# Hybrid layer with gated linear attention, differential attention and a gated merge

A Trainium2 kernel in Tile, and a series of changes to it. Each change is traced through the code, then its result is given.

The kernel streams weight halves through the `raw`, `hi` and `lo` tiles of `wpool`, splitting each into a rounded high part and a remainder, and `token_major` and `channel_major` multiply them with a split operand (`xh`, `xl` for the input) in three matmuls per block of 128. `take` keeps the emission of halves `AHEAD` of their use. The side work (constants, forget gate, linear-attention scores, differential heads) is written as generators in `tasks`, and `pump(n)` advances the first `n` of them, one by default, within the token-major weight groups and between the channel-major ones. Large tiles share 32 slots of tag `u`, scratch tiles share eight of tag `t2`, and PSUM has four banks each for `mm` and `bg`. Reads, writes and slot releases are ordered by tile dependencies recorded in the order in which the code is traced, so the pump schedule decides which version of a tile a reader sees.

## The inputs

The reference program's inputs, by name, type and shape:

~~~text
x: float32 [1, 256, 2048]
pre_norm_g: float32 [1, 2048]
post_norm_g: float32 [1, 2048]
w_in: float32 [1, 2048, 18448]
gla_gk_w2: float32 [1, 16, 1024]
gla_gk_b: float32 [1, 1024]
gla_norm_g: float32 [1, 512]
diff_lambda: float32 [1, 4, 64]
diff_norm_g: float32 [1, 128]
w_branch_a: float32 [1, 2048, 2048]
w_branch_b: float32 [1, 2048, 2048]
w_out: float32 [1, 2048, 2048]
~~~

## The kernel

This version passes the check below.

~~~python
from contextlib import ExitStack
import concourse.bass as bass
from concourse import mybir
from concourse._compat import with_exitstack
F32 = mybir.dt.float32
F32R = mybir.dt.float32r
BF16 = mybir.dt.bfloat16
U8 = mybir.dt.uint8
AF = mybir.ActivationFunctionType
ALU = mybir.AluOpType
AX = mybir.AxisListType
P = 128
D = 2048
S = 256
KT = D // P
EPS = 1e-6
LAM_INIT = 0.2
LEVELS = (1, 2, 4, 8, 16, 32, 64)
VG = (416, 416, 416, 416, 400)
RANK = 16
AHEAD = 4
WARM = 11
def chunk_plan():
    plan = []
    at = 0
    for g, n in enumerate(VG):
        lr = RANK if g == 0 else 0
        plan.append((f"v{g}", "tok", "w_in", ([(6144, RANK)] if lr else []) + [(2048 + at, n - lr if lr else n)]))
        at += n - lr
    for hf in range(2):
        for name, base in (("k", 1024), ("q", 0)):
            for c in range(4):
                plan.append((f"{name}{hf}{c}", "chan", "w_in", [(base + 512 * hf + P * c, P)]))
    for g in range(4):
        plan.append((f"ag{g}", "tok", "w_in", [(4096 + 512 * g, 512)]))
    o = 6144 + RANK
    def heads(g):
        plan.append((f"dv{g}", "tok", "w_in", [(o + 4096 + 512 * g, 512)]))
        plan.append((f"bg{g}", "tok", "w_in", [(o + 6144 + 512 * g, 512)]))
        for pair in range(2):
            for n, name in enumerate(("dq", "dk")):
                for c in (2 * pair, 2 * pair + 1):
                    plan.append((f"{name}{g}{c}", "chan", "w_in", [(o + 2048 * n + 512 * g + P * c, P)]))
    def gate(br, f):
        plan.append((f"m{br}{f}", "chan", "w_in", [(o + 8192 + 2048 * br + P * f, P)]))
    def branch(br, f):
        plan.append((f"y{br}{f}", "chan", ("w_branch_a", "w_branch_b")[br], [(P * f, P)]))
    heads(0)
    heads(1)
    for f in range(KT):
        gate(0, f)
        branch(0, f)
    heads(2)
    heads(3)
    for f in range(KT):
        gate(1, f)
    for f in range(KT):
        branch(1, f)
    for g in range(4):
        plan.append((f"o{g}", "tok", "w_out", [(512 * g, 512)]))
    return plan
@with_exitstack
def hybrid_kernel(ctx: ExitStack, tc, xt, xn, preg, postg, w, w2, gkb, glag, lamv, diffg, ident_d, causal_d, lmask_d, out):
    nc = tc.nc
    pe, act, dve, pool, sp = nc.tensor, nc.scalar, nc.vector, nc.gpsimd, nc.sync
    const = ctx.enter_context(tc.tile_pool(name="const", bufs=1))
    wpool = ctx.enter_context(tc.tile_pool(name="wpool", bufs=3))
    big = ctx.enter_context(tc.tile_pool(name="big", bufs=32))
    small = ctx.enter_context(tc.tile_pool(name="small", bufs=2))
    psum = ctx.enter_context(tc.tile_pool(name="psum", bufs=4, space=bass.MemoryType.PSUM))
    count = [0]
    def u(shape, name, dtype=F32):
        count[0] += 1
        return big.tile(shape, dtype, tag="u", name=f"{name}_{count[0]}")
    def sm(shape, name, dtype=F32, bufs=2):
        count[0] += 1
        return small.tile(shape, dtype, tag=name, name=f"{name}_{count[0]}", bufs=bufs)
    def t2(shape, name):
        count[0] += 1
        return small.tile(shape, F32, tag="t2", name=f"{name}_{count[0]}", bufs=8)
    def ps(tag):
        count[0] += 1
        return psum.tile([P, 512], F32, tag=tag, name=f"{tag}_{count[0]}")
    def f32(ap):
        return ap.bitcast(F32)
    plan = chunk_plan()
    halves = []
    off = 0
    for key, kind, _, cols in plan:
        n = sum(c for _, c in cols)
        size = (4 if kind == "tok" else KT) * n
        for _ in range(KT // 4 if kind == "tok" else 1):
            halves += [(key, off, size, 0), (key, off, size, 1)]
            off += size * P
    ready = {}
    emitted = [0]
    raws = {}
    def emit_half():
        j = emitted[0]
        emitted[0] += 1
        key, at, size, h = halves[j]
        if h == 0:
            raws[at] = wpool.tile([P, 2048], F32, tag="raw", name=f"raw_{at}")
        raw = raws[at]
        src = w[at : at + P * size].rearrange("(p n) -> p n", p=P)
        n = size // 2
        fine = 2 if j == 0 else 1
        if h == 0:
            if j < 8:
                load_x(j)
            for a, b in ((0, n // 2), (n // 2, n), (n, size)) if j == 0 else ((0, n), (n, size)) if j < 8 else ((0, size),):
                i = sp.dma_start(raw[:, a:b], src[:, a:b])
                if j < 8:
                    tc.keep_in_program_order(i)
            if j < 8:
                load_x(j + 1)
        if j < 8:
            prep_x(2 * j)
            if j:
                prep_x(2 * j + 1)
        if key == "o3" and j + 1 < len(halves):
            hi_t, lo_t = u([P, 1024], "keep", F32R), u([P, 1024], "keep", F32R)
        else:
            hi_t = wpool.tile([P, 1024], F32R, tag="hi", name=f"hi_{j}")
            lo_t = wpool.tile([P, 1024], F32R, tag="lo", name=f"lo_{j}")
        for i in range(fine):
            a, b = n * i // fine, n * (i + 1) // fine
            r = raw[:, n * h + a : n * h + b]
            act.activation(hi_t[:, a:b], r, AF.Copy)
            dve.tensor_tensor(out=lo_t[:, a:b], in0=r, in1=f32(hi_t[:, a:b]), op=ALU.subtract)
            if j == 0 and i == 0:
                prep_x(1)
        ready[j] = (key, hi_t, lo_t)
    used = [0]
    def take(key):
        j = used[0]
        used[0] += 1
        while emitted[0] < min(j + 1 + AHEAD, len(halves)):
            emit_half()
        name, hi, lo = ready.pop(j)
        assert name == key, (name, key)
        return hi, lo
    xh = [u([P, 4, S], "xh", F32R) for _ in range(4)]
    xl = [u([P, 4, S], "xl", F32R) for _ in range(4)]
    preg_s = const.tile([P, KT], F32, name="preg_s")
    pool.dma_start(preg_s, preg)
    act.preload_act_table_set("natural_log_exp_and_others")
    xraw = [u([P, 4, S], "xraw") for _ in range(4)]
    def load_x(i):
        tc.keep_in_program_order(sp.dma_start(xraw[i // 2][:, 2 * (i % 2) : 2 * (i % 2) + 2, :], xt[:, 2 * i : 2 * i + 2, :]))
    def prep_x(kt):
        i, j = kt // 4, kt % 4
        src = xraw[i][:, j, :]
        g = preg_s[:, kt : kt + 1]
        hi = xh[i][:, j, :]
        act.activation(hi, src, AF.Copy, scale=g)
        dve.scalar_tensor_tensor(out=xl[i][:, j, :], in0=src, scalar=g, in1=f32(hi), op0=ALU.mult, op1=ALU.subtract)
    ssum = t2([P, 512], "ssum")
    def square_x(i):
        src = xraw[i // 2][:, 2 * (i % 2) : 2 * (i % 2) + 2, :].rearrange("p a t -> p (a t)")
        t = t2([P, 512], "xsq") if i else ssum
        act.activation(t, src, AF.Square)
        if i:
            pool.tensor_tensor(out=ssum, in0=ssum, in1=t, op=ALU.add)
    ident = const.tile([P, P], F32, name="ident")
    causal = const.tile([P, 3, P], F32, name="causal")
    lmask = const.tile([P, len(LEVELS) + 2, S], U8, name="lmask")
    w2_raw = u([P, 1024], "w2_raw")
    w2_s = u([P, 1024], "w2_s", F32R)
    pool.memset(w2_raw, 0.0)
    gkb_s = const.tile([P, 8], F32, name="gkb_s")
    glag_s = const.tile([P, 4], F32, name="glag_s")
    diffg_s = const.tile([P, 1], F32, name="diffg_s")
    lam_s = sm([P, 4, 64], "lam_s", bufs=1)
    def load_constants():
        for i in range(4):
            tc.keep_in_program_order(sp.dma_start(w2_raw[32 * i : 32 * i + RANK, :], w2))
        tc.keep_in_program_order(sp.dma_start(ident, ident_d))
        for t, src in ((gkb_s, gkb), (glag_s, glag), (diffg_s, diffg), (causal, causal_d)):
            tc.keep_in_program_order(sp.dma_start(t, src))
        tc.keep_in_program_order(sp.dma_start(lam_s, lamv.partition_broadcast(P)))
        yield
        for n in range(0, len(LEVELS) + 2, 4):
            m = min(4, len(LEVELS) + 2 - n)
            t = u([P, 4, S], "lmask")
            tc.keep_in_program_order(sp.dma_start(t[:, :m, :], lmask_d[:, n : n + m, :]))
            pool.tensor_copy(lmask[:, n : n + m, :], t[:, :m, :])
            yield
    ones = const.tile([P, P], F32, name="ones")
    dve.memset(ones, 1.0)
    warm = ps("bg")
    for _ in range(WARM):
        pe.matmul(warm[:, :P], ones, ones, start=True, stop=True)
    rstd = const.tile([P, 2], F32, name="rstd")
    half_rstd = const.tile([P, 2], F32, name="half_rstd")
    rstd_bc = const.tile([P, S], F32, name="rstd_bc")
    neg_lam = const.tile([P, 1], F32, name="neg_lam")
    neg_half = const.tile([P, 8], F32, name="neg_half")
    pool.memset(neg_half, -0.5)
    def rsqrt(dst, src):
        pool.tensor_tensor(out=dst, in0=src, in1=neg_half[:, : src.free_size()], op=ALU.pow)
    def norm():
        bank = ps("bg")
        for b in range(2):
            for i in range(2):
                c = S * i + P * b
                pe.matmul(bank[:, 2 * b : 2 * b + 2], ssum[:, c : c + P], ones[:, :2], start=i == 0, stop=i == 1)
        tot = sm([P, 2], "ssq2", bufs=1)
        dve.tensor_scalar(out=tot, in0=bank[:, :4].rearrange("p (b i) -> p b i", b=2)[:, :, 0], scalar1=1.0 / D, scalar2=EPS, op0=ALU.mult, op1=ALU.add)
        rsqrt(rstd, tot)
        dve.tensor_scalar(out=half_rstd, in0=rstd, scalar1=0.5, scalar2=None, op0=ALU.mult)
    def norm_row():
        bank = ps("bg")
        for b in range(2):
            diag = sm([P, P], "diag")
            dve.tensor_scalar(out=diag, in0=ident, scalar1=rstd[:, b : b + 1], scalar2=None, op0=ALU.mult)
            pe.matmul(bank[:, P * b : P * b + P], ones, diag, start=True, stop=True)
        dve.tensor_copy(rstd_bc, bank[:, :S])
    def lam():
        prod = sm([P, 2, 64], "lamp", bufs=1)
        for i in range(2):
            dve.tensor_tensor(out=prod[:, i, :], in0=lam_s[:, 2 * i, :], in1=lam_s[:, 2 * i + 1, :], op=ALU.mult)
        dots = sm([P, 2], "lamd", bufs=1)
        dve.tensor_reduce(out=dots, in_=prod, op=ALU.add, axis=AX.X)
        act.activation(dots, dots, AF.Exp)
        dve.tensor_scalar(out=neg_lam, in0=dots[:, 1:2], scalar1=dots[:, 0:1], scalar2=-LAM_INIT, op0=ALU.subtract, op1=ALU.add)
        dve.tensor_scalar(out=diffg_s, in0=diffg_s, scalar1=1.0 - LAM_INIT, scalar2=None, op0=ALU.mult)
    def x_ops(kt):
        return xh[kt // 4][:, kt % 4, :], xl[kt // 4][:, kt % 4, :]
    tasks = []
    DONE = object()
    latest = [None]
    def pump(n=1):
        with tc.issue_after(latest[0]):
            for task in tasks[:n]:
                if next(task, DONE) is DONE:
                    tasks.remove(task)
    def product(out, pairs, first, last):
        for n, (lhs, rhs) in enumerate(pairs):
            i = pe.matmul(out, lhs, rhs, start=first and n == 0, stop=last and n == len(pairs) - 1)
        return i.ins
    def token_major(key, n, ops, step=1):
        banks = [ps("mm"), ps("mm")]
        for q in range(8):
            hi, lo = take(key)
            for j in range(2):
                kt = 2 * q + j
                wh, wl = hi[:, n * j : n * j + n], lo[:, n * j : n * j + n]
                ah, al = ops(kt)
                for b in range(2):
                    t = slice(P * b, P * b + P)
                    latest[0] = product(banks[b][:, :n], ((ah[:, t], wh), (ah[:, t], wl), (al[:, t], wh)), kt == 0, kt == KT - 1)
            if q % 2:
                pump(step)
        return banks
    def channel_major(key, ops):
        o = ps("mm")[:, :S]
        for h in range(2):
            hi, lo = take(key)
            for j in range(8):
                kt = 8 * h + j
                wh, wl = hi[:, P * j : P * j + P], lo[:, P * j : P * j + P]
                ah, al = ops(kt)
                latest[0] = product(o, ((wh, ah), (wh, al), (wl, ah)), kt == 0, kt == KT - 1)
        return o
    def gate(bank, b, dst):
        t = t2([P, 512], "tanh")
        act.activation(t, bank, AF.Tanh, scale=half_rstd[:, b : b + 1])
        dve.scalar_tensor_tensor(out=dst, in0=t, scalar=1.0, in1=bank, op0=ALU.add, op1=ALU.mult)
    def split_out(bank, hi, lo, gain):
        act.activation(hi, bank, AF.Copy, scale=gain)
        dve.scalar_tensor_tensor(out=lo, in0=bank, scalar=gain, in1=f32(hi), op0=ALU.mult, op1=ALU.subtract)
    vh = [u([P, 2, 512], "vh", F32R) for _ in range(4)]
    vl = [u([P, 2, 512], "vl", F32R) for _ in range(4)]
    lr = u([P, 2, P], "lr")
    pool.memset(lr, 0.0)
    gp = [u([P, 2, 4, P], "gp") for _ in range(2)]
    ones_r = const.tile([P, P], F32R, name="ones_r")
    act.activation(ones_r, ones, AF.Copy)
    def forget_gate():
        bank = ps("bg")
        for b in range(2):
            pe.transpose(bank[:, P * b : P * b + P], lr[:, b, :], ident)
        top = t2([P, 512], "lrh").bitcast(F32R)
        lrt = sm([P, S], "lrt", F32R, bufs=1)
        act.activation(top[:, :S], bank[:, :S], AF.Copy)
        for i in (0, 64):
            act.activation(lrt[i : i + 32, :], bank[i : i + 32, :S], AF.Copy)
            r = slice(i + 32, i + 64)
            dve.tensor_tensor(out=lrt[r, :], in0=bank[r, :S], in1=f32(top[r, :S]), op=ALU.subtract)
        top = u([P, 1024], "w2h", F32R)
        r = slice(64, P)
        act.activation(w2_s[:64, :], w2_raw[:64, :], AF.Copy)
        act.activation(top[r, :], w2_raw[r, :], AF.Copy)
        dve.tensor_tensor(out=w2_s[r, :], in0=w2_raw[r, :], in1=f32(top[r, :]), op=ALU.subtract)
        yield
        for hf in range(2):
            for c in range(2):
                bank = ps("bg")
                for i in range(2):
                    ct = 4 * hf + 2 * c + i
                    o = bank[:, S * i : S * i + S]
                    pe.matmul(o, w2_s[:, P * ct : P * ct + P], lrt, start=True, stop=True)
                for i in range(2):
                    ct = 4 * hf + 2 * c + i
                    act.activation(gp[hf][:, :, 2 * c + i, :], bank[:, S * i : S * i + S].rearrange("p (b t) -> p b t", b=2), AF.Identity, bias=gkb_s[:, ct : ct + 1])
            yield
        e = [u([P, 1024], "e") for _ in range(2)]
        z = [t.rearrange("p b c t -> p (b c t)") for t in gp]
        for hf in range(2):
            act.activation(e[hf], z[hf], AF.Abs)
            yield
            act.activation(e[hf], e[hf], AF.Exp, scale=-1.0)
            yield
        for hf in range(2):
            act.activation(e[hf], e[hf], AF.Ln, bias=1.0)
        for hf in range(2):
            yield
            dve.scalar_tensor_tensor(out=z[hf], in0=z[hf], scalar=0.0, in1=e[hf], op0=ALU.min, op1=ALU.subtract)
    def evacuate(start, banks, n, lo):
        c0 = start
        while lo < n:
            h, c = c0 // 512, c0 % 512
            m = min(n - lo, 512 - c)
            for b in range(2):
                src, r = banks[b][:, lo : lo + m], rstd[:, b : b + 1]
                hi = vh[h][:, b, c : c + m]
                act.activation(hi, src, AF.Copy, scale=r)
                dve.scalar_tensor_tensor(out=vl[h][:, b, c : c + m], in0=src, scalar=r, in1=f32(hi), op0=ALU.mult, op1=ALU.subtract)
            lo += m
            c0 += m
    def first_group(banks):
        for i in range(8):
            square_x(i)
            if i == 3:
                yield
        yield
        norm()
        for b in range(2):
            for i in range(4):
                act.activation(lr[:, b, 32 * i : 32 * i + RANK], banks[b][:, :RANK], AF.Copy, scale=rstd[:, b : b + 1])
        evacuate(0, banks, VG[0], RANK)
        yield
    start = VG[0] - RANK
    for g, n in enumerate(VG):
        banks = token_major(f"v{g}", n, x_ops)
        if g == 0:
            tasks.append(first_group(banks))
            tasks.append(load_constants())
            continue
        evacuate(start, banks, n, 0)
        start += n
        if g == 2:
            with tc.issue_after(latest[0]):
                norm_row()
            lam()
            tasks.append(forget_gate())
    att = [None, None]
    def view(t, off, *dims):
        base = t[:, 0:1] if len(t.shape) == 2 else t.rearrange("p a b c -> p (a b c)")[:, 0:1]
        return bass.AP(base.tensor, base.offset + off, [list(base.ap[0])] + [list(d) for d in dims])
    def gla_scores(hf, q, k):
        pre = gp[hf]
        suf = u([P, 2, 4, P], "suf")
        aall = u([P, 3, 2, P], "att")
        a = aall[:, :2]
        ah, al = u([P, 3, 2, P], "ath", F32R), u([P, 3, 2, P], "atl", F32R)
        att[hf] = ah, al
        flat3 = "p a h t -> p (a h t)"
        es, eh, el = aall.rearrange(flat3), ah.rearrange(flat3), al.rearrange(flat3)
        pairs = "p (g i t) -> p g i t"
        def add_pairs(dst, src, n):
            dst = dst.rearrange("p (g t) -> p g t", t=n)
            src = src.rearrange(pairs, i=2, t=n)
            pool.tensor_tensor(out=dst, in0=src[:, :, 0, :], in1=src[:, :, 1, :], op=ALU.add)
        pool.tensor_tensor(out=suf, in0=q, in1=k, op=ALU.mult)
        add_pairs(es[:, :512], suf.rearrange("p b c t -> p (b c t)"), P)
        pool.memset(suf, 0.0)
        yield
        for n, m in enumerate(LEVELS):
            segs = 256 // m
            late = ((512 - m, 2), (2 * m, segs), (1, m))
            early = ((512 + m, 2), (2 * m, segs), (1, m))
            xq = t2([P, 512], "xq")
            xqv = xq.rearrange("p (b s m) -> p b s m", b=2, m=m)
            if m > 1:
                xk = t2([P, 512], "xk")
                xkv = view(xk, 0, (m, 2), (2 * m, segs), (1, m))
            act.activation(xqv, view(pre, m, *late), AF.Exp, scale=1.0 / 16.0)
            dve.tensor_tensor(out=xqv, in0=xqv, in1=view(q, m, *late), op=ALU.mult)
            if m == 1:
                pool.tensor_tensor(out=xqv, in0=xqv, in1=view(k, 0, *early), op=ALU.mult)
                add_pairs(es[:, 512:], xq, 64)
                act.activation(eh, es, AF.Copy)
                dve.tensor_tensor(out=el, in0=es, in1=f32(eh), op=ALU.subtract)
                pool.memset(a, 0.0)
            else:
                act.activation(xkv, view(suf, 0, *early), AF.Exp, scale=1.0 / 16.0)
                dve.tensor_tensor(out=xkv, in0=xkv, in1=view(k, 0, *early), op=ALU.mult)
            dve.tensor_tensor(out=view(suf, 0, *early), in0=view(suf, 0, *early), in1=view(pre, 2 * m - 1, (513 - 2 * m, 2), (2 * m, segs), (0, m)), op=ALU.add)
            dve.tensor_tensor(out=view(pre, m, *late), in0=view(pre, m, *late), in1=view(pre, m - 1, (513, 2), (2 * m, segs), (0, m)), op=ALU.add)
            yield
            bank = ps("bg")
            if m == 1:
                yield
                full = ps("bg")
                for o, c in ((full, slice(0, 512)), (bank[:, :S], slice(512, 768))):
                    pe.matmul(o, ones_r, eh[:, c], start=True, stop=False)
                    pe.matmul(o, ones_r, el[:, c], start=False, stop=True)
                dve.copy_predicated(a.rearrange("p b h t -> p (b h t)"), lmask[:, 7:9, :].rearrange("p a t -> p (a t)"), full)
            else:
                for h in range(2):
                    o = bank[:, :S].rearrange("p (b h t) -> p b h t", b=2, h=2)[:, :, h, :]
                    for i in range(2):
                        c = 2 * h + i
                        pe.matmul(o, xk[:, P * c : P * c + P], xq.rearrange("p (b c t) -> p b c t", b=2, c=4)[:, :, c, :], start=i == 0, stop=i == 1)
            dims = ((256 - m, 2), (2 * m, P // m), (1, m))
            dve.copy_predicated(view(aall, m, *dims), lmask[:, n, :].rearrange("p (b s m) -> p b s m", b=2, m=m), bank[:, :S].rearrange("p (b s m) -> p b s m", b=2, m=m))
            yield
        xq = t2([P, 512], "xq")
        xk = t2([P, 512], "xk")
        flat = "p c t -> p (c t)"
        act.activation(xq, pre[:, 1].rearrange(flat), AF.Exp, scale=1.0 / 16.0)
        dve.tensor_tensor(out=xq, in0=xq, in1=q[:, 1].rearrange(flat), op=ALU.mult)
        act.activation(xk, suf[:, 0].rearrange(flat), AF.Exp, scale=1.0 / 16.0)
        dve.tensor_tensor(out=xk, in0=xk, in1=k[:, 0].rearrange(flat), op=ALU.mult)
        yield
        bank = ps("bg")
        for h in range(2):
            for i in range(2):
                c = slice(P * (2 * h + i), P * (2 * h + i) + P)
                pe.matmul(bank[:, P * h : P * h + P], xk[:, c], xq[:, c], start=i == 0, stop=i == 1)
        act.activation(aall[:, 2].rearrange(flat), bank[:, :S], AF.Copy)
        act.activation(ah, aall, AF.Copy)
        dve.tensor_tensor(out=al, in0=aall, in1=f32(ah), op=ALU.subtract)
        yield
    for hf in range(2):
        ts = {}
        for name in ("k", "q"):
            ts[name] = u([P, 2, 4, P], name)
            for c in range(4):
                o = channel_major(f"{name}{hf}{c}", x_ops).rearrange("p (b t) -> p b t", b=2)
                bc = rstd_bc.rearrange("p (b t) -> p b t", b=2)
                if name == "k":
                    dve.tensor_tensor(out=ts[name][:, :, c, :], in0=o, in1=bc, op=ALU.mult)
                else:
                    dve.scalar_tensor_tensor(out=ts[name][:, :, c, :], in0=o, scalar=1.0 / 16.0, in1=bc, op0=ALU.mult, op1=ALU.mult)
                pump(1)
        tasks.append(gla_scores(hf, ts["q"], ts["k"]))
    oah = [u([P, 2, 2, S], "oah", F32R) for _ in range(4)]
    oal = [u([P, 2, 2, S], "oal", F32R) for _ in range(4)]
    def gla_out(hf, gates):
        og = []
        for h in range(2):
            (ah, al), xh_, xl_ = att[hf], vh[2 * hf + h], vl[2 * hf + h]
            banks = [ps("bg"), ps("bg")]
            trio = lambda i, b: ((ah[:, i, h, :], xh_[:, b, :]), (ah[:, i, h, :], xl_[:, b, :]), (al[:, i, h, :], xh_[:, b, :]))
            product(banks[0], trio(0, 0), True, True)
            product(banks[1], trio(2, 0), True, False)
            product(banks[1], trio(1, 1), False, True)
            ssq = sm([P, 2], "gssq")
            junk = sm([P, 512], "junk", BF16, bufs=1)
            for b in range(2):
                act.activation(junk, banks[b], AF.Square, accum_out=ssq[:, b : b + 1])
            dve.tensor_scalar(out=ssq, in0=ssq, scalar1=1.0 / 512.0, scalar2=EPS, op0=ALU.mult, op1=ALU.add)
            rsqrt(ssq, ssq)
            dve.tensor_tensor(out=ssq, in0=ssq, in1=half_rstd, op=ALU.mult)
            o = gates[h]
            for b in range(2):
                dve.scalar_tensor_tensor(out=o[:, b, :], in0=banks[b], scalar=ssq[:, b : b + 1], in1=o[:, b, :], op0=ALU.mult, op1=ALU.mult)
            og.append(o)
            yield
        for j in range(4):
            bank = ps("bg")
            for h in range(2):
                for b in range(2):
                    pe.transpose(bank[:, P * (2 * h + b) : P * (2 * h + b) + P], og[h][:, b, P * j : P * j + P], ident)
            i = 2 * hf + j // 2
            hi = oah[i][:, j % 2].rearrange("p h t -> p (h t)")
            lo = oal[i][:, j % 2].rearrange("p h t -> p (h t)")
            split_out(bank, hi, lo, glag_s[:, j : j + 1])
            if j % 2:
                yield
    gates = []
    for g in range(4):
        banks = token_major(f"ag{g}", 512, x_ops)
        t = u([P, 2, 512], "ua")
        for b in range(2):
            gate(banks[b], b, t[:, b, :])
        gates.append(t)
        if g % 2:
            tasks.append(gla_out(g // 2, gates[g - 1 :]))
    obh, obl = [], []
    def diff_split(tq, tk, q2, kh, kl):
        for m in range(2):
            own, other = slice(64 * m, 64 * m + 64), slice(64 - 64 * m, P - 64 * m)
            act.activation(q2[own, m], tq[own], AF.Copy)
            dve.tensor_tensor(out=q2[other, m], in0=tq[own], in1=f32(q2[own, m]), op=ALU.subtract)
            act.activation(kh[own, m], tk[own], AF.Copy)
            act.activation(kh[other, m], tk[own], AF.Copy)
            dve.tensor_tensor(out=kl[own], in0=tk[own], in1=f32(kh[own, m]), op=ALU.subtract)
        yield
    def diff_pair(g, pair, q2, kh, kl, vv, uu):
        oh, ol = obh[g], obl[g]
        cm = causal.rearrange("p a t -> p (a t)")
        cuts = ((0, P), (P, 3 * P))
        yield
        for h in (2 * pair, 2 * pair + 1):
            i2 = h % 2
            prob = [t2([P, 384], f"prob{m}") for m in range(2)]
            mx = sm([P, 4], "mx", bufs=3)
            z = sm([P, 4], "z", bufs=3)
            banks = [ps("bg"), ps("bg")]
            for b in range(2):
                lo, up = cuts[b]
                t, n = slice(P * b, P * b + P), up - lo
                for m in range(2):
                    pe.matmul(banks[m][:, lo:up], q2[:, m, i2, t], kh[:, m, i2, :n], start=True, stop=False)
                for m in range(2):
                    r = slice(64 * m, 64 * m + 64)
                    pe.matmul(banks[m][:, lo:up], q2[r, m, i2, t], kl[r, i2, :n], start=False, stop=True)
            for m in range(2):
                for b in range(2):
                    lo, up = cuts[b]
                    dve.tensor_tensor_reduce(out=prob[m][:, lo:up], in0=banks[m][:, lo:up], in1=cm[:, lo:up], scale=1.0, scalar=-3e38, op0=ALU.add, op1=ALU.max, accum_out=mx[:, 2 * m + b : 2 * m + b + 1])
            dve.tensor_scalar(out=mx, in0=mx, scalar1=-0.125, scalar2=None, op0=ALU.mult)
            for m in range(2):
                for b in range(2):
                    lo, up = cuts[b]
                    i = 2 * m + b
                    act.activation(prob[m][:, lo:up], prob[m][:, lo:up], AF.Exp, scale=0.125, bias=mx[:, i : i + 1], accum_out=z[:, i : i + 1])
            yield
            c = sm([P, 2], "c", bufs=2)
            dve.reciprocal(out=c, in_=z[:, 2:4])
            dve.scalar_tensor_tensor(out=c, in0=z[:, 0:2], scalar=neg_lam, in1=c, op0=ALU.mult, op1=ALU.mult)
            for b in range(2):
                lo, up = cuts[b]
                dve.scalar_tensor_tensor(out=prob[0][:, lo:up], in0=prob[1][:, lo:up], scalar=c[:, b : b + 1], in1=prob[0][:, lo:up], op0=ALU.mult, op1=ALU.add)
            yield
            bank = ps("bg")
            for i in range(3):
                pe.transpose(bank[:, P * i : P * i + P], prob[0][:, P * i : P * i + P], ident)
            wt = t2([P, 384], "wt")
            act.activation(wt, bank[:, :384], AF.Copy)
            yield
            if h % 2 == 0:
                og = t2([P, 2, 2, P], "ogb")
            bank = ps("bg")
            hv = slice(P * h, P * h + P)
            pe.matmul(bank[:, :P], wt[:, :P], vv[:, 0, hv], start=True, stop=True)
            pe.matmul(bank[:, P : 2 * P], wt[:, P : 2 * P], vv[:, 0, hv], start=True, stop=False)
            pe.matmul(bank[:, P : 2 * P], wt[:, 2 * P :], vv[:, 1, hv], start=False, stop=True)
            ssq = sm([P, 2], "dssq", bufs=2)
            junk = sm([P, P], "junkd", BF16, bufs=1)
            for b in range(2):
                act.activation(junk, bank[:, P * b : P * b + P], AF.Square, accum_out=ssq[:, b : b + 1])
            e = sm([P, 2], "de", bufs=2)
            dve.scalar_tensor_tensor(out=e, in0=z[:, 0:2], scalar=EPS, in1=z[:, 0:2], op0=ALU.mult, op1=ALU.mult)
            dve.scalar_tensor_tensor(out=e, in0=ssq, scalar=1.0 / 128.0, in1=e, op0=ALU.mult, op1=ALU.add)
            rsqrt(e, e)
            dve.tensor_tensor(out=e, in0=e, in1=half_rstd, op=ALU.mult)
            for b in range(2):
                dve.scalar_tensor_tensor(out=og[:, h % 2, b, :], in0=bank[:, P * b : P * b + P], scalar=e[:, b : b + 1], in1=uu[:, b, hv], op0=ALU.mult, op1=ALU.mult)
            yield
        bank = ps("bg")
        for i in range(2):
            for b in range(2):
                pe.transpose(bank[:, P * (2 * i + b) : P * (2 * i + b) + P], og[:, i, b, :], ident)
        hi = oh[:, 2 * pair : 2 * pair + 2, :].rearrange("p h t -> p (h t)")
        lo = ol[:, 2 * pair : 2 * pair + 2, :].rearrange("p h t -> p (h t)")
        split_out(bank, hi, lo, diffg_s)
        yield
    def diff_heads(g):
        banks = token_major(f"dv{g}", 512, x_ops)
        vv = u([P, 2, 512], "dv")
        for b in range(2):
            act.activation(vv[:, b, :], banks[b], AF.Copy, scale=rstd[:, b : b + 1])
        banks = token_major(f"bg{g}", 512, x_ops)
        uu = u([P, 2, 512], "ub")
        for b in range(2):
            gate(banks[b], b, uu[:, b, :])
        obh.append(u([P, 4, S], "obh", F32R))
        obl.append(u([P, 4, S], "obl", F32R))
        for pair in range(2):
            ts = []
            for name in ("dq", "dk"):
                t = t2([P, 2, S], name)
                for c in range(2):
                    o = channel_major(f"{name}{g}{2 * pair + c}", x_ops)
                    dve.tensor_tensor(out=t[:, c, :], in0=o, in1=rstd_bc, op=ALU.mult)
                    pump(1)
                ts.append(t)
            parts = u([P, 2, 2, S], "q2", F32R), u([P, 2, 2, S], "kh", F32R), u([P, 2, S], "kl", F32R)
            tasks.insert(0, diff_split(*ts, *parts))
            tasks.append(diff_pair(g, pair, *parts, vv, uu))
    def a_ops(kt):
        h, j = kt // 4, kt % 4
        i = 2 * (h // 2) + j // 2
        return oah[i][:, j % 2, h % 2, :], oal[i][:, j % 2, h % 2, :]
    def b_ops(kt):
        return obh[kt // 4][:, kt % 4, :], obl[kt // 4][:, kt % 4, :]
    def merge_gate(br, f, dst):
        o = channel_major(f"m{br}{f}", x_ops)
        dve.tensor_tensor(out=dst, in0=o, in1=rstd_bc, op=ALU.mult)
        act.activation(dst, dst, AF.Tanh, scale=0.5)
    diff_heads(0)
    diff_heads(1)
    part = [u([P, 4, S], "part") for _ in range(4)]
    for f in range(KT):
        t = sm([P, S], "mgate", bufs=3)
        merge_gate(0, f, t)
        pump(1)
        o = channel_major(f"y0{f}", a_ops)
        dve.scalar_tensor_tensor(out=part[f // 4][:, f % 4, :], in0=t, scalar=1.0, in1=o, op0=ALU.add, op1=ALU.mult)
        pump(1)
    diff_heads(2)
    diff_heads(3)
    gb = [u([P, 4, S], "gateb") for _ in range(4)]
    for f in range(KT):
        merge_gate(1, f, gb[f // 4][:, f % 4, :])
        pump(2)
    while tasks:
        pump()
    mh = [u([P, 4, S], "mh", F32R) for _ in range(4)]
    ml = [u([P, 4, S], "ml", F32R) for _ in range(4)]
    for f in range(KT):
        o = channel_major(f"y1{f}", b_ops)
        i, j = f // 4, f % 4
        t = gb[i][:, j, :]
        dve.scalar_tensor_tensor(out=t, in0=t, scalar=1.0, in1=o, op0=ALU.add, op1=ALU.mult)
        dve.tensor_tensor(out=t, in0=t, in1=part[i][:, j, :], op=ALU.add)
        hi = mh[i][:, j, :]
        act.activation(hi, t, AF.Copy, scale=0.5)
        dve.scalar_tensor_tensor(out=ml[i][:, j, :], in0=t, scalar=0.5, in1=f32(hi), op0=ALU.mult, op1=ALU.subtract)
    pg = [u([P, 1024], "pg") for _ in range(2)]
    for i in range(2):
        sp.dma_start(pg[i], postg[1024 * i : 1024 * i + 1024].partition_broadcast(P))
    xres = []
    for b in range(2):
        xres.append([])
        for i in range(2):
            t = u([P, 1024], "xres")
            sp.dma_start(t, xn[P * b : P * b + P, 1024 * i : 1024 * i + 1024])
            xres[b].append(t)
    yg = [[u([P, 1024], "yg") for _ in range(2)] for _ in range(2)]
    ssq = sm([P, 2, 5], "ossq", bufs=1)
    def m_ops(kt):
        return mh[kt // 4][:, kt % 4, :], ml[kt // 4][:, kt % 4, :]
    def square(b, bank, n, i):
        junk = sm([P, 512], "junk", BF16, bufs=1)
        act.activation(junk[:, :n], bank, AF.Square, accum_out=ssq[:, b, i : i + 1])
    def gain(b, bank, lo, n):
        c = slice(lo % 1024, lo % 1024 + n)
        dve.tensor_tensor(out=yg[b][lo // 1024][:, c], in0=bank, in1=pg[lo // 1024][:, c], op=ALU.mult)
    def subtotal(b, parts):
        r = sm([P, 1], "or", bufs=2)
        dve.tensor_reduce(out=r, in_=ssq[:, b, :parts], op=ALU.add, axis=AX.X)
        dve.tensor_scalar(out=r, in0=r, scalar1=1.0 / D, scalar2=EPS, op0=ALU.mult, op1=ALU.add)
        return r
    def last_part(b, bank, lo, n, i, r):
        square(b, bank, n, i)
        dve.scalar_tensor_tensor(out=r, in0=ssq[:, b, i : i + 1], scalar=1.0 / D, in1=r, op0=ALU.mult, op1=ALU.add)
        rsqrt(r, r)
        gain(b, bank, lo, n)
        for lo, up, mixed, queue in ((0, 512, False, sp), (512, 1024, False, act), (1024, 1536, False, sp), (1536, 2048, False, act)):
            c = slice(lo % 1024, lo % 1024 + up - lo)
            t, x = yg[b][lo // 1024][:, c], xres[b][lo // 1024][:, c]
            if mixed:
                act.activation(t, t, AF.Copy, scale=r)
                pool.tensor_tensor(out=t, in0=t, in1=x, op=ALU.add)
            else:
                dve.scalar_tensor_tensor(out=t, in0=t, scalar=r, in1=x, op0=ALU.mult, op1=ALU.add)
            queue.dma_start(out[P * b : P * b + P, lo:up], t)
    for g in range(3):
        banks = token_major(f"o{g}", 512, m_ops)
        for b in range(2):
            square(b, banks[b], 512, g)
            gain(b, banks[b], 512 * g, 512)
    bank = ps("mm")
    kept = []
    for q in range(8):
        kept.append(take("o3"))
        for j in range(2):
            wh, wl = (t[:, 512 * j : 512 * j + 512] for t in kept[q])
            ah, al = (t[:, :P] for t in m_ops(2 * q + j))
            product(bank, ((ah, wh), (ah, wl), (al, wh)), q + j == 0, q == 7 and j == 1)
    last_part(0, bank, 1536, 512, 3, subtotal(0, 3))
    for c in range(2):
        bank = ps("mm")
        for kt in range(KT):
            lo = 512 * (kt % 2) + 256 * c
            wh, wl = (t[:, lo : lo + 256] for t in kept[kt // 2])
            ah, al = (t[:, P:] for t in m_ops(kt))
            product(bank[:, :256], ((ah, wh), (ah, wl), (al, wh)), kt == 0, kt == KT - 1)
        if c == 0:
            square(1, bank[:, :256], 256, 3)
            gain(1, bank[:, :256], 1536, 256)
            r = subtotal(1, 4)
        else:
            last_part(1, bank[:, :256], 1792, 256, 4, r)
def kernel(**inputs):
    import numpy as np
    import concourse.bacc as bacc
    import concourse.tile as tile
    from concourse.bass_utils import run_bass_kernel_spmd
    a = {n: np.asarray(x) for n, x in inputs.items()}
    f = np.float32
    flip = lambda t: np.concatenate([t[:P], t[P:][::-1]], axis=0)
    x = flip(a["x"][0])
    mats = {n: a[n][0] for n in ("w_in", "w_branch_a", "w_branch_b", "w_out")}
    pieces = []
    for _, kind, src, cols in chunk_plan():
        m = np.concatenate([mats[src][:, c : c + n] for c, n in cols], axis=1) if len(cols) > 1 else mats[src][:, cols[0][0] : cols[0][0] + cols[0][1]]
        n = m.shape[1]
        t = m.reshape(KT, P, n).transpose(1, 0, 2)
        for q in range(4) if kind == "tok" else (None,):
            s = t if q is None else t[:, 4 * q : 4 * q + 4]
            pieces.append(np.ascontiguousarray(s).reshape(-1))
    w = np.concatenate(pieces)
    i = np.arange(P)
    low = i[None, :] <= i[:, None]
    causal = np.stack([np.where(low, 0.0, -1e30), np.zeros((P, P)), np.where(low.T, 0.0, -1e30)], axis=1).astype(f)
    lmask = np.zeros((P, len(LEVELS) + 2, S), f)
    for n, m in enumerate(LEVELS):
        for b in range(2):
            for c, t in enumerate(t for t in range(P) if (t // m) % 2 == 1 - b):
                ok = i // m == t // m + (1 if b else -1)
                for h in range(2):
                    lmask[:, n, 128 * b + 64 * h + c] = ok
    eye = np.eye(P, dtype=f)
    for r in range(2):
        lmask[:, len(LEVELS) + r] = np.concatenate([eye, eye], axis=1)
    arrays = {
        "xt": np.ascontiguousarray(x.T.reshape(KT, P, S).transpose(1, 0, 2)),
        "xn": np.ascontiguousarray(x),
        "preg": np.ascontiguousarray(a["pre_norm_g"][0].reshape(KT, P).T),
        "postg": np.ascontiguousarray(a["post_norm_g"][0]),
        "w": w,
        "w2": np.ascontiguousarray(a["gla_gk_w2"][0]),
        "gkb": np.ascontiguousarray(a["gla_gk_b"][0].reshape(8, P).T),
        "glag": np.ascontiguousarray(a["gla_norm_g"][0].reshape(4, P).T),
        "lamv": np.ascontiguousarray(a["diff_lambda"][0]),
        "diffg": np.ascontiguousarray(a["diff_norm_g"][0].reshape(P, 1)),
        "ident": np.eye(P, dtype=f),
        "causal": causal,
        "lmask": lmask,
    }
    nc = bacc.Bacc("TRN2", target_bir_lowering=False, num_devices=1)
    args = [nc.dram_tensor(f"in_{n}_dram", v.shape, mybir.dt.from_np(v.dtype), kind="ExternalInput").ap() for n, v in arrays.items()]
    args.append(nc.dram_tensor("out_0_dram", (S, D), F32, kind="ExternalOutput").ap())
    with tile.TileContext(nc) as tc:
        hybrid_kernel(tc, *args)
    r = run_bass_kernel_spmd(nc, [{f"in_{n}_dram": v for n, v in arrays.items()}], core_ids=[0])
    return flip(r.results[0]["out_0_dram"]).reshape(1, S, D)
~~~

## The check

Each version is built for the chip and then run in the instruction-level simulator with its race detector on. The run must end, and the outputs must be finite and agree with the reference within bounds. A version can fail by a data race (a PSUM bank conflict among them), a semaphore race, a deadlock, NaN or inf, wrong values, a read of memory that it has not written, or a refusal by the build. The simulator fills memory that was never written with NaN and refuses most reads of bytes that still belong to an earlier tile. Tile gives a tile its slot at its first write; tiles of one tag take their slots in the order in which the code first writes them, while other ready work may be reordered; a deadlock over slots is found when the kernel is built.

## Change 1, to the kernel above

~~~diff
--- before.py
+++ after.py
@@ -19,7 +19,7 @@
 VG = (416, 416, 416, 416, 400)
 RANK = 16
 AHEAD = 4
-WARM = 11
+WARM = 8
 def chunk_plan():
     plan = []
     at = 0
@@ -147,7 +147,7 @@
     act.preload_act_table_set("natural_log_exp_and_others")
     xraw = [u([P, 4, S], "xraw") for _ in range(4)]
     def load_x(i):
-        tc.keep_in_program_order(sp.dma_start(xraw[i // 2][:, 2 * (i % 2) : 2 * (i % 2) + 2, :], xt[:, 2 * i : 2 * i + 2, :]))
+        sp.dma_start(xraw[i // 2][:, 2 * (i % 2) : 2 * (i % 2) + 2, :], xt[:, 2 * i : 2 * i + 2, :])
     def prep_x(kt):
         i, j = kt // 4, kt % 4
         src = xraw[i][:, j, :]
@@ -174,11 +174,11 @@
     lam_s = sm([P, 4, 64], "lam_s", bufs=1)
     def load_constants():
         for i in range(4):
-            tc.keep_in_program_order(sp.dma_start(w2_raw[32 * i : 32 * i + RANK, :], w2))
-        tc.keep_in_program_order(sp.dma_start(ident, ident_d))
+            sp.dma_start(w2_raw[32 * i : 32 * i + RANK, :], w2)
+        sp.dma_start(ident, ident_d)
         for t, src in ((gkb_s, gkb), (glag_s, glag), (diffg_s, diffg), (causal, causal_d)):
-            tc.keep_in_program_order(sp.dma_start(t, src))
-        tc.keep_in_program_order(sp.dma_start(lam_s, lamv.partition_broadcast(P)))
+            sp.dma_start(t, src)
+        sp.dma_start(lam_s, lamv.partition_broadcast(P))
         yield
         for n in range(0, len(LEVELS) + 2, 4):
             m = min(4, len(LEVELS) + 2 - n)
~~~

The change cuts `WARM` from 11 to 8 and drops `tc.keep_in_program_order` from the `sp` loads in `load_x` and from all loads in `load_constants` except those for `lmask`. Two things are to be checked: whether every reader of `xraw`, `w2_raw`, `ident` and `lam_s` still waits for its load, and whether the still-pinned `raw` and `lmask` loads can always obtain slots.

`load_x(j)` and `load_x(j + 1)` are traced by the even halves in `emit_half`, ahead of the `prep_x` calls that read `xraw`; `square_x` runs only in `first_group`, during v1. `w2_raw` gets its `pool.memset` at setup and then four loads, `ident` and `lam_s` one load each, these loads all in the first pump of v2. `norm_row`, `lam` and `forget_gate` are traced after v2. Each read follows its load on the same tile, so the recorded write-then-read dependency makes it wait, pinned or not.

The pinned loads for j < 8 fill four `raw` tiles through three slots. The fourth needs the first one's slot, which halves 0 and 1 free; their two `hi` and two `lo` tiles fit three slots each without any matmul. Before the `lmask` loads 18 `u` tiles have been written: four each of `xh`, `xl` and `xraw`, `w2_raw`, `lr`, and four of `vh` and `vl`. Three more make 21 of 32. `warm` has no reader, so its matmul count touches no value.

Verdict: it passes the check.

Result: the version passed the check.

## Change 2, to the kernel above

~~~diff
--- before.py
+++ after.py
@@ -109,15 +109,14 @@
             if j < 8:
                 load_x(j)
             for a, b in ((0, n // 2), (n // 2, n), (n, size)) if j == 0 else ((0, n), (n, size)) if j < 8 else ((0, size),):
-                i = sp.dma_start(raw[:, a:b], src[:, a:b])
-                if j < 8:
-                    tc.keep_in_program_order(i)
+                sp.dma_start(raw[:, a:b], src[:, a:b])
             if j < 8:
                 load_x(j + 1)
         if j < 8:
             prep_x(2 * j)
             if j:
                 prep_x(2 * j + 1)
+                square_x(j)
         if key == "o3" and j + 1 < len(halves):
             hi_t, lo_t = u([P, 1024], "keep", F32R), u([P, 1024], "keep", F32R)
         else:
~~~

The change unpins the early `raw` loads and calls `square_x(j)` from `emit_half` for `j` from 1 to 7, leaving `first_group` as it was. Two things are to be checked: whether the loads still fill `raw` and `xraw` in an order their slots can satisfy, and whether `ssum` is already written whenever `pool.tensor_tensor` in `square_x` reads it.

The first eight halves use four `raw` tiles on three slots, each read by two halves. The fourth waits for halves 0 and 1, whose `hi` and `lo` tiles fit three slots each. `load_x` keeps its pin, the four `xraw` tiles sit in 32 `u` slots, and `load_x(1)` is traced in half 0, before half 1 reads those columns. The loads can be satisfied in this order.

`square_x(i)` writes `ssum` alone only for `i` equal to 0; for any other `i` it squares into `xsq` and then runs `pool.tensor_tensor(out=ssum, in0=ssum, in1=t, op=ALU.add)`. The first `take` traces halves 0 to 4, so half 1 calls `square_x(1)` at once. `square_x(0)` is called in `first_group`, which starts at the first pump of v1, after all seven new calls.

The add of half 1 therefore reads `ssum` before anything has written it. On a chip the stray sum would do no harm: `square_x(0)` overwrites `ssum`, and `first_group` adds the other seven parts again before `norm`. The simulator refuses the read.

Verdict: it reads memory that it has not written, or goes out of bounds.

Result: the version read memory that it had not written, or went out of bounds.

~~~text
RuntimeError: Attempt to read data for sbuf tensor ssum_13_85 (id: 19) accessed memory that's uninitialized
~~~

## Change 3, on top of change 1

~~~diff
--- before.py
+++ after.py
@@ -109,15 +109,14 @@
             if j < 8:
                 load_x(j)
             for a, b in ((0, n // 2), (n // 2, n), (n, size)) if j == 0 else ((0, n), (n, size)) if j < 8 else ((0, size),):
-                i = sp.dma_start(raw[:, a:b], src[:, a:b])
-                if j < 8:
-                    tc.keep_in_program_order(i)
+                sp.dma_start(raw[:, a:b], src[:, a:b])
             if j < 8:
                 load_x(j + 1)
         if j < 8:
             prep_x(2 * j)
             if j:
                 prep_x(2 * j + 1)
+                square_x(j)
         if key == "o3" and j + 1 < len(halves):
             hi_t, lo_t = u([P, 1024], "keep", F32R), u([P, 1024], "keep", F32R)
         else:
@@ -130,6 +129,7 @@
             dve.tensor_tensor(out=lo_t[:, a:b], in0=r, in1=f32(hi_t[:, a:b]), op=ALU.subtract)
             if j == 0 and i == 0:
                 prep_x(1)
+                square_x(0)
         ready[j] = (key, hi_t, lo_t)
     used = [0]
     def take(key):
@@ -183,7 +183,7 @@
         for n in range(0, len(LEVELS) + 2, 4):
             m = min(4, len(LEVELS) + 2 - n)
             t = u([P, 4, S], "lmask")
-            tc.keep_in_program_order(sp.dma_start(t[:, :m, :], lmask_d[:, n : n + m, :]))
+            sp.dma_start(t[:, :m, :], lmask_d[:, n : n + m, :])
             pool.tensor_copy(lmask[:, n : n + m, :], t[:, :m, :])
             yield
     ones = const.tile([P, P], F32, name="ones")
@@ -329,32 +329,26 @@
                 dve.scalar_tensor_tensor(out=vl[h][:, b, c : c + m], in0=src, scalar=r, in1=f32(hi), op0=ALU.mult, op1=ALU.subtract)
             lo += m
             c0 += m
-    def first_group(banks):
-        for i in range(8):
-            square_x(i)
-            if i == 3:
-                yield
-        yield
-        norm()
-        for b in range(2):
-            for i in range(4):
-                act.activation(lr[:, b, 32 * i : 32 * i + RANK], banks[b][:, :RANK], AF.Copy, scale=rstd[:, b : b + 1])
-        evacuate(0, banks, VG[0], RANK)
-        yield
-    start = VG[0] - RANK
+    start = 0
     for g, n in enumerate(VG):
+        if g == 1:
+            tasks.append(load_constants())
         banks = token_major(f"v{g}", n, x_ops)
         if g == 0:
-            tasks.append(first_group(banks))
-            tasks.append(load_constants())
-            continue
-        evacuate(start, banks, n, 0)
-        start += n
-        if g == 2:
-            with tc.issue_after(latest[0]):
-                norm_row()
-            lam()
-            tasks.append(forget_gate())
+            norm()
+            for b in range(2):
+                for i in range(4):
+                    act.activation(lr[:, b, 32 * i : 32 * i + RANK], banks[b][:, :RANK], AF.Copy, scale=rstd[:, b : b + 1])
+            evacuate(0, banks, n, RANK)
+            start = n - RANK
+        else:
+            evacuate(start, banks, n, 0)
+            start += n
+            if g == 2:
+                with tc.issue_after(latest[0]):
+                    norm_row()
+                lam()
+                tasks.append(forget_gate())
     att = [None, None]
     def view(t, off, *dims):
         base = t[:, 0:1] if len(t.shape) == 2 else t.rearrange("p a b c -> p (a b c)")[:, 0:1]
@@ -362,12 +356,11 @@
     def gla_scores(hf, q, k):
         pre = gp[hf]
         suf = u([P, 2, 4, P], "suf")
+        pool.memset(suf, 0.0)
         aall = u([P, 3, 2, P], "att")
         a = aall[:, :2]
-        ah, al = u([P, 3, 2, P], "ath", F32R), u([P, 3, 2, P], "atl", F32R)
-        att[hf] = ah, al
-        flat3 = "p a h t -> p (a h t)"
-        es, eh, el = aall.rearrange(flat3), ah.rearrange(flat3), al.rearrange(flat3)
+        pool.memset(a, 0.0)
+        e2, es = u([P, 2, 4, P], "e2"), u([P, 768], "es")
         pairs = "p (g i t) -> p g i t"
         def add_pairs(dst, src, n):
             dst = dst.rearrange("p (g t) -> p g t", t=n)
@@ -391,9 +384,9 @@
             if m == 1:
                 pool.tensor_tensor(out=xqv, in0=xqv, in1=view(k, 0, *early), op=ALU.mult)
                 add_pairs(es[:, 512:], xq, 64)
+                eh, el = u([P, 768], "eh", F32R), u([P, 768], "el", F32R)
                 act.activation(eh, es, AF.Copy)
                 dve.tensor_tensor(out=el, in0=es, in1=f32(eh), op=ALU.subtract)
-                pool.memset(a, 0.0)
             else:
                 act.activation(xkv, view(suf, 0, *early), AF.Exp, scale=1.0 / 16.0)
                 dve.tensor_tensor(out=xkv, in0=xkv, in1=view(k, 0, *early), op=ALU.mult)
@@ -431,6 +424,8 @@
                 c = slice(P * (2 * h + i), P * (2 * h + i) + P)
                 pe.matmul(bank[:, P * h : P * h + P], xk[:, c], xq[:, c], start=i == 0, stop=i == 1)
         act.activation(aall[:, 2].rearrange(flat), bank[:, :S], AF.Copy)
+        ah, al = u([P, 3, 2, P], "ath", F32R), u([P, 3, 2, P], "atl", F32R)
+        att[hf] = ah, al
         act.activation(ah, aall, AF.Copy)
         dve.tensor_tensor(out=al, in0=aall, in1=f32(ah), op=ALU.subtract)
         yield
@@ -491,7 +486,8 @@
         if g % 2:
             tasks.append(gla_out(g // 2, gates[g - 1 :]))
     obh, obl = [], []
-    def diff_split(tq, tk, q2, kh, kl):
+    def diff_split(tq, tk):
+        q2, kh, kl = u([P, 2, 2, S], "q2", F32R), u([P, 2, 2, S], "kh", F32R), u([P, 2, S], "kl", F32R)
         for m in range(2):
             own, other = slice(64 * m, 64 * m + 64), slice(64 - 64 * m, P - 64 * m)
             act.activation(q2[own, m], tq[own], AF.Copy)
@@ -499,11 +495,13 @@
             act.activation(kh[own, m], tk[own], AF.Copy)
             act.activation(kh[other, m], tk[own], AF.Copy)
             dve.tensor_tensor(out=kl[own], in0=tk[own], in1=f32(kh[own, m]), op=ALU.subtract)
-        yield
-    def diff_pair(g, pair, q2, kh, kl, vv, uu):
+        return q2, kh, kl
+    def diff_pair(g, pair, tq, tk, vv, uu):
         oh, ol = obh[g], obl[g]
+        q2, kh, kl = diff_split(tq, tk)
         cm = causal.rearrange("p a t -> p (a t)")
         cuts = ((0, P), (P, 3 * P))
+        yield
         yield
         for h in (2 * pair, 2 * pair + 1):
             i2 = h % 2
@@ -590,9 +588,7 @@
                     dve.tensor_tensor(out=t[:, c, :], in0=o, in1=rstd_bc, op=ALU.mult)
                     pump(1)
                 ts.append(t)
-            parts = u([P, 2, 2, S], "q2", F32R), u([P, 2, 2, S], "kh", F32R), u([P, 2, S], "kl", F32R)
-            tasks.insert(0, diff_split(*ts, *parts))
-            tasks.append(diff_pair(g, pair, *parts, vv, uu))
+            tasks.append(diff_pair(g, pair, ts[0], ts[1], vv, uu))
     def a_ops(kt):
         h, j = kt // 4, kt % 4
         i = 2 * (h // 2) + j // 2
~~~

The change unpins the remaining loads, moves the squares into `emit_half`, inlines `first_group`, gives `gla_scores` separate score tiles, and runs `diff_split` inside `diff_pair`. Two things are to be checked: whether the 32 `u` slots cover `suf`, `aall`, `es`, `eh` and `el` beside the other live tiles, and whether the eight `t2` slots suffice while `dq` and `dk` await `diff_pair`.

At step 2 of `gla_scores(1)` the `u` tiles in use are 16 of `xh`, `xl`, `vh`, `vl`, one `gp`, `k`, `q`, the first half's `ath` and `atl`, three `ua`, and `suf`, `aall`, `es`, `eh`, `el`: 29. The last three end with level m == 1. Four `ua`, `dv` and `ub` bring the count back to 29, and the second `ath` and `atl` are written after the last reads of `gp`, `k`, `q` and `suf`: 27 of 32.

`dq` and `dk` are read only in the first step of their `diff_pair`, and `pump(1)` steps the head task alone. Pair (0, 0) starts in `diff_heads(1)`. At its second head, `dq` and `dk` of pairs (0, 1), (1, 0) and (1, 1) hold six `t2` slots, and its `ogb` and new `prob0` make eight.

`prob1` needs a ninth. `prob0` and `ogb` are freed by later steps of this pair, behind `prob1`. Freeing the (0, 1) tiles needs `diff_split` to write `q2`, a `u` tile first written after `obh[0]`; this pair's closing `split_out` writes `obh[0]`, also behind `prob1`. The other pairs' splits come later still. None of the eight slots can be freed.

Verdict: it deadlocks.

Result: the version deadlocked.

~~~text
DeadlockException: Deadlock detected!
Tile prob1_263_4526 (needed by I-4541, InstCustomDveAnt from kernel.py::523) is waiting for a slot of tag 't2' of pool 'small' (bufs=8); all of that tag's slots are held by dk_197_3493, dk_240_4172, dk_260_4464, dq_191_3362, dq_234_4038, dq_250_4321, ogb_255_4448, prob0_262_4525.
Tile mm_335_5680 (needed by I-5687, InstMatmult from kernel.py::240) is waiting for a slot of tag 'mm' of pool 'psum' (bufs=4); all of that tag's slots are held by mm_307_5242, mm_321_5403, mm_327_5536, mm_333_5612.
Tile mgate_332_5611 (needed by I-5671, InstTensorTensor from kernel.py::600) is waiting for a slot of tag 'mgate' of pool 'small' (bufs=3); all of that tag's slots are held by mgate_303_5174, mgate_313_5318, mgate_323_5468.
[cut]
~~~

## Change 4, to the kernel above

~~~diff
--- before.py
+++ after.py
@@ -19,7 +19,7 @@
 VG = (416, 416, 416, 416, 400)
 RANK = 16
 AHEAD = 4
-WARM = 11
+WARM = 8
 def chunk_plan():
     plan = []
     at = 0
@@ -118,6 +118,7 @@
             prep_x(2 * j)
             if j:
                 prep_x(2 * j + 1)
+                square_x(j)
         if key == "o3" and j + 1 < len(halves):
             hi_t, lo_t = u([P, 1024], "keep", F32R), u([P, 1024], "keep", F32R)
         else:
@@ -130,6 +131,7 @@
             dve.tensor_tensor(out=lo_t[:, a:b], in0=r, in1=f32(hi_t[:, a:b]), op=ALU.subtract)
             if j == 0 and i == 0:
                 prep_x(1)
+                square_x(0)
         ready[j] = (key, hi_t, lo_t)
     used = [0]
     def take(key):
@@ -329,32 +331,26 @@
                 dve.scalar_tensor_tensor(out=vl[h][:, b, c : c + m], in0=src, scalar=r, in1=f32(hi), op0=ALU.mult, op1=ALU.subtract)
             lo += m
             c0 += m
-    def first_group(banks):
-        for i in range(8):
-            square_x(i)
-            if i == 3:
-                yield
-        yield
-        norm()
-        for b in range(2):
-            for i in range(4):
-                act.activation(lr[:, b, 32 * i : 32 * i + RANK], banks[b][:, :RANK], AF.Copy, scale=rstd[:, b : b + 1])
-        evacuate(0, banks, VG[0], RANK)
-        yield
-    start = VG[0] - RANK
+    start = 0
     for g, n in enumerate(VG):
+        if g == 1:
+            tasks.append(load_constants())
         banks = token_major(f"v{g}", n, x_ops)
         if g == 0:
-            tasks.append(first_group(banks))
-            tasks.append(load_constants())
-            continue
-        evacuate(start, banks, n, 0)
-        start += n
-        if g == 2:
-            with tc.issue_after(latest[0]):
-                norm_row()
-            lam()
-            tasks.append(forget_gate())
+            norm()
+            for b in range(2):
+                for i in range(4):
+                    act.activation(lr[:, b, 32 * i : 32 * i + RANK], banks[b][:, :RANK], AF.Copy, scale=rstd[:, b : b + 1])
+            evacuate(0, banks, n, RANK)
+            start = n - RANK
+        else:
+            evacuate(start, banks, n, 0)
+            start += n
+            if g == 2:
+                with tc.issue_after(latest[0]):
+                    norm_row()
+                lam()
+                tasks.append(forget_gate())
     att = [None, None]
     def view(t, off, *dims):
         base = t[:, 0:1] if len(t.shape) == 2 else t.rearrange("p a b c -> p (a b c)")[:, 0:1]
~~~

The change cuts `WARM` to 8, moves the `square_x` calls into `emit_half`, replaces `first_group` with inline code after the first group, and queues `load_constants` before the second. Two things are to be checked: whether `ssum` is first written by `square_x(0)` and holds all eight parts when `norm` reads it, and whether `load_constants` is traced far enough before `norm_row` and `lam` read its tiles.

Half 0 calls `square_x(0)` after `prep_x(1)`, and there `t` is `ssum`, so `act.activation(t, src, AF.Square)` writes it without reading it. Halves 1 to 7 each square into `xsq` and add into `ssum`, one after another through the tile dependency. The columns for half j come from `load_x(j)`, traced in that half or the one before. `ssum` and seven `xsq` tiles are eight tiles for eight `t2` slots. By the end of v0, `take` has traced halves 0 to 11, so the matmuls of `norm`, traced after that group, read all eight parts.

`load_constants` is queued before v1, whose four pumps trace the first loads and then the three `lmask` chunks. `norm_row` reads `ident` and `lam` reads `lam_s` and `diffg_s` after v2, a whole group later; `forget_gate` is queued after them. Of the tiles written elsewhere, `norm` itself reads only `ssum`, `ones` and `neg_half`. Inline, `rstd` is written before `lr` and `evacuate` use it, and `start` becomes 416 - 16 = 400, the columns just evacuated.

Verdict: it passes the check.

Result: the version passed the check.

## Change 5, to the kernel above

~~~diff
--- before.py
+++ after.py
@@ -229,6 +229,7 @@
         return xh[kt // 4][:, kt % 4, :], xl[kt // 4][:, kt % 4, :]
     tasks = []
     DONE = object()
+    done = set()
     latest = [None]
     def pump(n=1):
         with tc.issue_after(latest[0]):
@@ -433,6 +434,7 @@
         act.activation(aall[:, 2].rearrange(flat), bank[:, :S], AF.Copy)
         act.activation(ah, aall, AF.Copy)
         dve.tensor_tensor(out=al, in0=aall, in1=f32(ah), op=ALU.subtract)
+        done.add(f"scores{hf}")
         yield
     for hf in range(2):
         ts = {}
@@ -451,6 +453,8 @@
     oal = [u([P, 2, 2, S], "oal", F32R) for _ in range(4)]
     def gla_out(hf, gates):
         og = []
+        while f"scores{hf}" not in done:
+            yield
         for h in range(2):
             (ah, al), xh_, xl_ = att[hf], vh[2 * hf + h], vl[2 * hf + h]
             banks = [ps("bg"), ps("bg")]
@@ -481,6 +485,7 @@
             split_out(bank, hi, lo, glag_s[:, j : j + 1])
             if j % 2:
                 yield
+        done.add(f"out{hf}")
     gates = []
     for g in range(4):
         banks = token_major(f"ag{g}", 512, x_ops)
@@ -491,7 +496,7 @@
         if g % 2:
             tasks.append(gla_out(g // 2, gates[g - 1 :]))
     obh, obl = [], []
-    def diff_split(tq, tk, q2, kh, kl):
+    def diff_split(g, pair, tq, tk, q2, kh, kl):
         for m in range(2):
             own, other = slice(64 * m, 64 * m + 64), slice(64 - 64 * m, P - 64 * m)
             act.activation(q2[own, m], tq[own], AF.Copy)
@@ -499,12 +504,14 @@
             act.activation(kh[own, m], tk[own], AF.Copy)
             act.activation(kh[other, m], tk[own], AF.Copy)
             dve.tensor_tensor(out=kl[own], in0=tk[own], in1=f32(kh[own, m]), op=ALU.subtract)
+        done.add(f"split{g}{pair}")
         yield
     def diff_pair(g, pair, q2, kh, kl, vv, uu):
         oh, ol = obh[g], obl[g]
         cm = causal.rearrange("p a t -> p (a t)")
         cuts = ((0, P), (P, 3 * P))
-        yield
+        while f"split{g}{pair}" not in done:
+            yield
         for h in (2 * pair, 2 * pair + 1):
             i2 = h % 2
             prob = [t2([P, 384], f"prob{m}") for m in range(2)]
@@ -571,11 +578,11 @@
         split_out(bank, hi, lo, diffg_s)
         yield
     def diff_heads(g):
-        banks = token_major(f"dv{g}", 512, x_ops)
+        banks = token_major(f"dv{g}", 512, x_ops, 2)
         vv = u([P, 2, 512], "dv")
         for b in range(2):
             act.activation(vv[:, b, :], banks[b], AF.Copy, scale=rstd[:, b : b + 1])
-        banks = token_major(f"bg{g}", 512, x_ops)
+        banks = token_major(f"bg{g}", 512, x_ops, 2)
         uu = u([P, 2, 512], "ub")
         for b in range(2):
             gate(banks[b], b, uu[:, b, :])
@@ -588,10 +595,10 @@
                 for c in range(2):
                     o = channel_major(f"{name}{g}{2 * pair + c}", x_ops)
                     dve.tensor_tensor(out=t[:, c, :], in0=o, in1=rstd_bc, op=ALU.mult)
-                    pump(1)
+                    pump(2)
                 ts.append(t)
             parts = u([P, 2, 2, S], "q2", F32R), u([P, 2, 2, S], "kh", F32R), u([P, 2, S], "kl", F32R)
-            tasks.insert(0, diff_split(*ts, *parts))
+            tasks.insert(0, diff_split(g, pair, *ts, *parts))
             tasks.append(diff_pair(g, pair, *parts, vv, uu))
     def a_ops(kt):
         h, j = kt // 4, kt % 4
@@ -605,6 +612,8 @@
         act.activation(dst, dst, AF.Tanh, scale=0.5)
     diff_heads(0)
     diff_heads(1)
+    while not {"out0", "out1"} <= done:
+        pump()
     part = [u([P, 4, S], "part") for _ in range(4)]
     for f in range(KT):
         t = sm([P, S], "mgate", bufs=3)
~~~

The change advances two tasks per pump inside `diff_heads`, makes `gla_out` and `diff_pair` yield until flags in `done` are set, and pumps for both outputs before the first branch. Two things are to be checked: whether each flag is added only after the last write its waiter depends on, and whether the eight `t2` slots can be freed in order with two tasks interleaved.

`done.add(f"scores{hf}")` follows the subtraction that writes `al`, after `ah`; the split flag follows the last write of `kl`; the out flag follows the fourth `split_out`. In `tasks`, `gla_scores(1)` stands before `gla_out(1)`, and each `diff_split` is inserted at index 0 with its `diff_pair` appended, so a waiter never blocks its producer. `gla_out(1)` yields from the second pump of bg0 while scores 1 goes from step 11 to its end. Only then, in pair 1 of `diff_heads(0)`, does it trace a matmul on `ah`. It ends in dv1, so the new loop before `part` has nothing left to wait for.

`gla_out` takes no `t2` tile. A suspended `diff_pair` holds at most three `t2` tiles, for example `ogb`, `prob0` and `prob1`. The widest overlap is in bg1: pair (0, 0) writes the second head's `prob0` and `prob1` beside its `ogb`, while pair (0, 1) still holds its first two: five of eight. `dq` and `dk` are read by `diff_split` at the head of the queue on the next pump, and the count stays within five there too.

Verdict: it passes the check.

Result: the version passed the check.
